# A change to a kernel

A Trainium2 kernel in Tile. Each change is traced through the code before it is run; then its result is given, and at the end why.

## The inputs

From the reference program:

~~~python
D_MODEL = 1024
BATCH = 1
SEQ = 512
DEPTH = 2
DEC_BATCH = 1
DEC_SEQ = 256
PAST_LEN = 128
A_GROUPS = ((128, 1), (512, 4), (2048, 16))
A_HEADS = 8
A_HEAD_DIM = 64
A_WIDTH = A_HEADS * A_HEAD_DIM
A_QKV_W = len(A_GROUPS) * A_WIDTH
B_HEADS = 4
B_DK = 128
B_DV = 256
B_KW = B_HEADS * B_DK
B_VW = B_HEADS * B_DV
B_GATE_RANK = 16
B_GATE_TAU = 16.0
B_CHUNK = 64
D_FF = 4 * D_MODEL
EPS = 1e-6
NEG = -1e30
IN_SPLITS = [A_QKV_W, A_QKV_W, A_QKV_W,
             B_KW, B_KW, B_VW, B_VW,
             B_GATE_RANK, B_GATE_RANK,
             D_MODEL, D_MODEL]
IN_COLS = int(sum(IN_SPLITS))
IN_SPLIT_POINTS = [int(c) for c in np.cumsum(IN_SPLITS)[:-1]]
kernel_name = "hybrid_dilated_gla_encoder"
_drawn_inputs = setup_inputs
def setup_inputs(seed: int = 0) -> dict:
    key = jax.random.key(seed)
    ks = jax.random.split(key, 16)
    f32 = jnp.float32
    def nrm(k, shape, scale):
        return jax.random.normal(k, shape, f32) * scale
    return {
        "x_prompt": nrm(ks[0], (BATCH, SEQ, D_MODEL), 1.0),
        "x_sample": nrm(ks[1], (DEC_BATCH, DEC_SEQ, D_MODEL), 1.0),
        "norm_mix_g": 1.0 + nrm(ks[2], (DEPTH, D_MODEL), 0.02),
        "w_in": nrm(ks[3], (DEPTH, D_MODEL, IN_COLS), D_MODEL ** -0.5),
        "gla_w_gate_fwd": nrm(ks[4], (DEPTH, B_GATE_RANK, B_KW), B_GATE_RANK ** -0.5),
        "gla_b_gate_fwd": nrm(ks[5], (DEPTH, B_KW), 0.1),
        "gla_w_gate_bwd": nrm(ks[6], (DEPTH, B_GATE_RANK, B_KW), B_GATE_RANK ** -0.5),
        "gla_b_gate_bwd": nrm(ks[7], (DEPTH, B_KW), 0.1),
        "gla_norm_g": 1.0 + nrm(ks[8], (DEPTH, B_DV), 0.02),
        "w_branch_a": nrm(ks[9], (DEPTH, A_WIDTH, D_MODEL), A_WIDTH ** -0.5),
        "w_branch_b": nrm(ks[10], (DEPTH, B_VW, D_MODEL), B_VW ** -0.5),
        "w_out": nrm(ks[11], (DEPTH, D_MODEL, D_MODEL), D_MODEL ** -0.5),
        "norm_ffn_g": 1.0 + nrm(ks[12], (DEPTH, D_MODEL), 0.02),
        "w_ff1": nrm(ks[13], (DEPTH, D_MODEL, D_FF), D_MODEL ** -0.5),
        "w_ff2": nrm(ks[14], (DEPTH, D_FF, D_MODEL), D_FF ** -0.5),
        "final_norm_g": 1.0 + nrm(ks[15], (D_MODEL,), 0.02),
    }
def setup_inputs(seed=0):
    import zlib
    import numpy as np
    out = dict(_drawn_inputs(seed))
    spreads = {}
    factors = {'norm_mix_g': 2.862,
     'gla_b_gate_fwd': 3.953,
     'gla_b_gate_bwd': 4.224,
     'gla_norm_g': 6.832,
     'final_norm_g': 8.11,
     'norm_ffn_g': 8.0}
    for name, (base, spread) in spreads.items():
        noise = np.random.default_rng([zlib.crc32(name.encode()), seed]).standard_normal(out[name].shape)
        drawn = base * np.exp(spread * noise) if base else spread * noise
        out[name] = __import__('jax').numpy.asarray(drawn.astype(out[name].dtype))
    for name, factor in factors.items():
        out[name] = (out[name] * factor).astype(out[name].dtype)
    return out
~~~

## The kernel

This version passes the check below. Parts that the changes do not touch are left out, as marked.

~~~python
from collections import deque
from contextlib import ExitStack
import numpy as np
import concourse.bass as bass
import concourse.tile as tile
from concourse import mybir
from concourse._compat import with_exitstack
F32 = mybir.dt.float32
F32R = mybir.dt.float32r
U8 = mybir.dt.uint8
AF = mybir.ActivationFunctionType
ALU = mybir.AluOpType
DM = 1024
SEQ = 512
DEC = 256
T = SEQ + DEC
DEPTH = 2
EPS = 1e-6
BIG = 1e30
NT = T // 128
NK = DM // 128
C_VA = 3072
# ... lines 23 to 26 left out
C_GL = 7680
C_GA = 7712
C_GB = 8736
SPLITS = ((0, SEQ), (SEQ, DEC))
V_SLICES = tuple((i * 264, min(264, 1568 - i * 264)) for i in range(6))
SLOPES = np.exp2(np.float32(-8.0) * np.arange(1, 25, dtype=np.float32) / np.float32(24)).astype(np.float32)
def shape_constants():
# ... lines 34 to 39 left out
    same = (p[None, :] % 4) == (p[:, None] % 4)
    half = (p[None, :] // 64) == (p[:, None] // 64)
# ... lines 42 to 66 left out
def encoder(ctx: ExitStack, tc: tile.TileContext, a, y_prompt, y_sample):
    nc = tc.nc
    PS = bass.MemoryType.PSUM
    cst = ctx.enter_context(tc.tile_pool(name="cst", bufs=1))
    big = ctx.enter_context(tc.tile_pool(name="big", bufs=36))
    wraw = ctx.enter_context(tc.tile_pool(name="wraw", bufs=2))
    wsp = ctx.enter_context(tc.tile_pool(name="wsp", bufs=6))
    stp = ctx.enter_context(tc.tile_pool(name="stp", bufs=2))
    pac = ctx.enter_context(tc.tile_pool(name="pac", bufs=3, space=PS))
    oht = ctx.enter_context(tc.tile_pool(name="oht", bufs=4))
    pmx = ctx.enter_context(tc.tile_pool(name="pmx", bufs=5, space=PS))
    drm = ctx.enter_context(tc.tile_pool(name="drm", bufs=1, space=bass.MemoryType.DRAM))
    scope = {}
    def b3(name, dt=F32, shape=(128, T)):
        return big.tile(list(shape), dt, tag="b3", name=name)
    def s1(name, dt=F32, shape=(128, 256)):
        return scope["s1"].tile(list(shape), dt, tag="s1", name=name)
    def k2(name, dt, tag="k2"):
        return scope[tag].tile([128, 2, 256], dt, tag=tag, name=name)
    def st(name, shape):
        return stp.tile(list(shape), F32, tag=name, name=name)
    def pm(name, shape=(128, 512)):
        return pmx.tile(list(shape), F32, tag="pm", name=name)
    def sub(out, x, hi):
        nc.vector.tensor_tensor(out, x, hi.bitcast(F32), op=ALU.subtract)
# ... lines 92 to 99 left out
    ident = cst.tile([128, 128], F32, name="ident")
    nc.vector.tensor_copy(ident, mats1[:, 256:384])
    ones = cst.tile([128, 128], F32, name="ones")
# ... lines 103 to 105 left out
    gmix = cst.tile([128, DEPTH, NK], F32, name="gmix")
    gffn = cst.tile([128, DEPTH, NK], F32, name="gffn")
# ... lines 108 to 110 left out
    qsc = cst.tile([128, 4, 2], F32, name="qsc")
# ... lines 112 to 114 left out
    glT = cst.tile([98, T], F32R, name="glT")
    wgate = cst.tile([98, 1024], F32R, name="wgate")
    v_dram = drm.tile([T, 1536], F32, name="v_dram")
    o_dram = drm.tile([T, 4, 132], F32, name="o_dram")
    x_dram = drm.tile([DM, T], F32, name="x_dram")
# ... lines 120 to 122 left out
    def wunit(parts, nk, nco):
        raw = wraw.tile([128, nk, nco], F32, tag="raw", name="raw")
        c = 0
        for src, n in parts:
            nc.sync.dma_start(out=raw[:, :, c:c + n], in_=src.rearrange("(k p) c -> p k c", p=128))
            c += n
        hi = wsp.tile([128, nk, nco], F32R, tag="w", name="whi")
        lo = wsp.tile([128, nk, nco], F32R, tag="w", name="wlo")
        nc.scalar.copy(hi, raw)
        sub(lo, raw, hi)
        return hi, lo
    def passes(hi, lo, xh, xl):
        return ((hi, xh), (hi, xl), (lo, xh))
    stream = deque()
    pending = deque()
    current = []
    def add(makers, body):
        entry = {"makers": list(makers), "units": [], "body": body}
        stream.append(entry)
        pending.extend((entry, m) for m in entry["makers"])
    def make_units(entry, ahead):
        while pending and (len(entry["units"]) < len(entry["makers"]) or ahead > 0):
            if len(entry["units"]) == len(entry["makers"]):
# ... lines 146 to 151 stand in the diff
                if not stream:
                    return None
                entry = stream.popleft()
                make_units(entry, 1)
                current.append(entry["body"](entry["units"]))
            try:
                return next(current[0])
            except StopIteration:
                current.clear()
    def run_dense():
        while dense_piece() is not None:
            pass
    def weave(steps, total):
        done = 0.0
        for i, step in enumerate(steps):
            step()
            while done < total * (i + 1) / len(steps):
                t = dense_piece()
                if t is None:
                    break
                done += t
# ... lines 173 to 178 left out
    def feat_tile(unit, ci, x, t0, n, i, evac):
        hi, lo = unit
        acc = pac.tile([128, 512], F32, tag="acc", name="acc")
# ... lines 182 to 187 left out
    def feat_dense(w, c0, x, evac, ncol=128, stagger=0, between=None):
        nkt = len(x)
        per = 8 // nkt
        head = ncol // 128 - stagger
        def maker(i, m):
            return lambda: wunit([(w[:nkt * 128, c0 + i * 128:c0 + (i + m) * 128], m * 128)], nkt, m * 128)
        def body(i):
            def f(units):
                for ci in range(per):
                    for t0, n in SPLITS:
                        yield from feat_tile(units[0], ci, x, t0, n, i + ci, evac)
            return f
        for i in range(0, head, per):
            add([maker(i, per)], body(i))
        if stagger:
            def f(units):
                for t0, n in SPLITS:
                    for i, u in enumerate(units):
# ... lines 206 to 214 stand in the diff
                    hi, lo = units[k // 4]
                    return [(y[:, bs], w[:, k % 4, :]) for w, y in passes(hi, lo, *x[k])]
                yield from mm_group(acc, nco, NK, operands, 3 * nco / 2400)
                evac(b, acc)
# ... lines 219 to 242 stand in the diff
        nc.vector.tensor_tensor(t, r, r, op=ALU.mult)
# ... lines 244 to 260 stand in the diff
        hi, lo = alloc_hi("sph", F32R), alloc_lo("spl2", F32R)
# ... lines 262 to 282 stand in the diff
        vsA = b3("vsA", shape=(128, 5, 128))
        vsB = b3("vsB", shape=(128, 3, 128))
        v1, v2 = b3("v1", shape=(128, NT, 128)), b3("v2", shape=(128, NT, 128))
        vd = v_dram
        for g, vv in ((1, v1), (2, v2)):
            cg = g * 512 + c
            nc.sync.dma_start(out=vv[:, 0:4, :], in_=vd[0:SEQ, cg:cg + 128].rearrange("(i r) c -> i r c", r=4))
            src = vd[SEQ:T, cg:cg + 128].rearrange("(i t r) c -> r i t c", t=2, r=2)
            for rr in range(2):
                nc.sync.dma_start(out=vv[rr * 64:(rr + 1) * 64, 4:6, :], in_=src[rr])
        for vv, t0, n in ((vsA, 0, SEQ), (vsB, SEQ, DEC)):
# ... lines 294 to 298 left out
        o0 = b3("o0", shape=(128, NT, 128))
        s0 = st("s0", (128, 2, NT, 2))
        def unit(kind, b):
            lo, hi = 0, 256
            if kind == 0:
                lo = 64 if b in (0, 4) else 0
                hi = 192 if b in (3, 5) else 256
            c0, kx = (lo, 128), (128 - lo, hi - 128)
            bs = slice(b * 128, (b + 1) * 128)
            oh = oht.tile([128, 132], F32, tag="oh", name="oh") if kind else None
            pr = []
            pT = []
            def scores():
                sp = pm("sp", (128, 2, 256))
                for hh in range(2):
                    pb = slice(hh * 64, hh * 64 + 64)
                    if kind == 0:
# ... lines 316 to 326 stand in the diff
                    t = s1("t")
                    nc.vector.tensor_tensor_reduce(out=t[:, lo:hi], in0=sp[:, hh, lo:hi], in1=bt[:, lo:hi], op0=ALU.add,
                                                   op1=ALU.min, scale=slope, scalar=3e38, accum_out=nm)
                    nc.scalar.activation(t[:, lo:hi], t[:, lo:hi], AF.Exp, bias=nm, scale=-1.0, accum_out=ls)
                    pr.append(t)
            def transposes():
                pt = pm("pt", (128, 2, 2, 128))
                for hh in range(2):
                    for g in range(2):
                        nc.tensor.transpose(pt[0:kx[g], g, hh, :], pr[hh][:, c0[g]:c0[g] + kx[g]], ident)
                for g in range(2):
                    t = s1("ptx", shape=(128, 2, 128))
                    pT.append(t)
                    (nc.vector.tensor_copy if g else nc.scalar.copy)(t[0:kx[g]], pt[0:kx[g], g])
            def values():
                op = pm("op", (128, 2, 64))
                for hh in range(2):
                    hc = slice(hh * 64, hh * 64 + 64)
                    vs, bl = (vsA, b) if b < 4 else (vsB, b - 4)
                    for g in range(2):
                        v = vs[0:kx[g], bl + g, hc] if kind == 0 else (v1, v2)[g][:, b, hc]
                        nc.tensor.matmul(op[:, hh, :], pT[g][0:kx[g], hh, :], v, start=(g == 0), stop=(g == 1))
                nc.vector.tensor_copy(oh[:, 0:128] if kind else o0[:, b, :], op.rearrange("p a b -> p (a b)"))
# ... lines 350 to 357 left out
        def combine():
# ... lines 359 to 374 left out
            for i, t in ((0, o0), (1, on)):
# ... lines 376 to 378 left out
                nc.vector.tensor_tensor(tv, tv, ev.to_broadcast([128, 2 * NT, 64]), op=ALU.mult)
            nc.vector.tensor_tensor(o0, o0, on, op=ALU.add)
        def finish():
            mt = b3("mt")
            for t0, n in SPLITS:
                tp = pm("tp")
                for j in range(n // 128):
                    nc.tensor.transpose(tp[:, j * 128:(j + 1) * 128], o0[:, t0 // 128 + j, :], ident)
                nc.vector.tensor_copy(mt[:, t0:t0 + n], tp[:, :n])
            nc.sync.dma_start(out=ma_dram[p * 128:(p + 1) * 128, :], in_=mt)
        return skewed([unit(kind, b) for kind in (1, 0) for b in range(NT)], 1) + [combine, finish]
    def skewed(stages, lag):
        n = len(stages[0])
        out = []
        for i in range(len(stages) + lag * (n - 1)):
            for j in reversed(range(n)):
# ... lines 395 to 431 stand in the diff
        need_kd = ((0, 1, 2, 4), (1, 2, 3, 5))
        kdh, kdl, qi, att, state, os = {}, {}, {}, {}, {}, {}
        dec = st("dec", (128, 2, NT))
        ssum = st("ssum", (128, NT))
        ktok = b3("ktok", shape=(128, NT, 128))
        mt = [b3("mbt") for _ in range(2)]
        def vv(b):
            i, j = divmod(b, 3)
            return vh[i][:, j, :], vl[i][:, j, :]
        def k_tokens():
            for t0, n in SPLITS:
                tp = pm("tp")
                for j in range(n // 128):
                    nc.tensor.transpose(tp[:, j * 128:(j + 1) * 128], kt[:, t0 + j * 128:t0 + (j + 1) * 128], ident)
                nc.scalar.copy(ktok[:, t0 // 128:(t0 + n) // 128, :], tp[:, :n].rearrange("p (b c) -> p b c", c=128))
        def pair(b):
# ... lines 448 to 458 left out
            def decays(d):
# ... lines 460 to 474 left out
                last = 127 if d == 0 else 0
# ... lines 476 to 507 left out
            def f():
                up = pm("up", (128, 256))
                for i, (x, y) in enumerate(passes(kdh[d, b], kdl[d, b], *vv(b))):
                    nc.tensor.matmul(up, x, y, start=(i == 0), stop=(i == 2))
                sn = s1("sn")
                prev = sums.pop((d, b), None)
                if prev is None:
                    nc.vector.tensor_copy(sn, up)
                else:
                    nc.vector.scalar_tensor_tensor(sn, prev, dec[:, d, b:b + 1], up, op0=ALU.mult, op1=ALU.add)
                sums[d, nxt] = sn
                sh, sl = s1("sh", F32R), s1("sl", F32R)
                nc.scalar.copy(sh, sn)
                sub(sl, sn, sh)
                state[d, nxt] = sh, sl
            return f
        def output(b):
            def f():
                op = pm("go", (128, 256))
                mm = list(passes(*att.pop(b), *vv(b)))
                for d in range(2):
                    if (d, b) in state:
                        mm += passes(*qi.pop((d, b)), *state.pop((d, b)))
                for i, (x, y) in enumerate(mm):
                    nc.tensor.matmul(op, x, y, start=(i == 0), stop=(i == len(mm) - 1))
                o = s1("o")
                nc.vector.tensor_copy(o, op)
                sq = s1("osq")
                nc.scalar.activation(sq, o, AF.Square, accum_out=ssum[:, b:b + 1])
                os[b] = o
            return f
        rs = []
        def scale():
# ... lines 541 to 544 left out
        def finish(b):
            def f():
                tp = pm("tp", (128, 2, 2, 128))
                for j in range(2):
                    i, jj = divmod(b + j, 3)
                    o = os[b + j]
                    nc.vector.scalar_tensor_tensor(o, o, rs[0][:, b + j:b + j + 1], gt[i][:, jj, :],
                                                   op0=ALU.mult, op1=ALU.mult)
                    for f in range(2):
                        nc.tensor.transpose(tp[:, f, j, :], o[:, f * 128:(f + 1) * 128], ident)
                for f in range(2):
                    dst = mt[f][:, b * 128:(b + 2) * 128]
                    src = tp[:, f].rearrange("p j c -> p (j c)")
                    nc.scalar.copy(dst, src) if f else nc.vector.tensor_copy(dst, src)
            return f
        def store():
            for f in range(2):
                nc.sync.dma_start(out=mb_dram[(2 * hd + f) * 128:(2 * hd + f + 1) * 128, :], in_=mt[f])
        (l4, a4, b4, t4), (l2, a2, b2, t2), (l0, a0, b0, t0) = (pair(b) for b in (4, 2, 0))
        return [l4, k_tokens, l2, a4, b4, l0, a2, t4, b2, carry(1, 5, 4), carry(0, 4, 5), a0, t2, b0, output(4),
# ... lines 565 to 598 stand in the diff
            cs = slice(i * 128, (i + 1) * 128)
            for r0 in (0, 32, 64):
                nc.sync.dma_start(out=raw[r0 + i * 16:r0 + (i + 1) * 16, :, cs], in_=a[w][l].rearrange("r (h c) -> r h c", h=4))
            for r0 in (96, 97):
                nc.sync.dma_start(out=raw[r0:r0 + 1, :, cs], in_=a[bs][l:l + 1].rearrange("o (h c) -> o h c", h=4))
# ... lines 604 to 669 stand in the diff
        ffp = ffn.enter_context(tc.tile_pool(name=f"ffp{l}", bufs=15))
        def f3(name, dt=F32, shape=(128, T)):
            return ffp.tile(list(shape), dt, tag="f3", name=name)
        sgb = []
        def gate_b(k):
# ... lines 675 to 681 stand in the diff
            gate_b(k)
        def evac(k, t0, n, acc):
            s = ta[k][:, t0:t0 + n]
            nc.vector.scalar_tensor_tensor(s, s, 1.0, acc[:, :n], op0=ALU.add, op1=ALU.mult)
        feat_dense(a["w_branch_a"][l], 0, xa, evac, ncol=DM)
        run_dense()
        xb = [split_from(mb_dram, k, f3 if k < 7 else b3, b3) for k in range(NK)]
        for k in range(4, NK):
            gate_b(k)
        mg = []
        def evac(k, t0, n, acc):
            s = sgb[k][:, t0:t0 + n]
            nc.vector.scalar_tensor_tensor(s, s, 1.0, acc[:, :n], op0=ALU.add, op1=ALU.mult)
            nc.vector.tensor_tensor(s, s, ta[k][:, t0:t0 + n], op=ALU.add)
            if len(mg) <= k:
                mg.append((b3("mgh", F32R), b3("mgl", F32R)))
            mh, ml = mg[k]
            nc.scalar.copy(mh[:, t0:t0 + n], s)
            sub(ml[:, t0:t0 + n], s, mh[:, t0:t0 + n])
        feat_dense(a["w_branch_b"][l], 0, xb, evac, ncol=DM)
        run_dense()
        xT = []
        for k in range(NK):
# ... lines 705 to 722 stand in the diff
                hid.append([None, None])
                def evac(ci, t0, n, acc, k=k, hid=hid):
                    if t0 == 0:
# ... lines 726 to 773 stand in the diff
def kernel(**inputs):
    import concourse.bacc as bacc
    from concourse.bass_utils import run_bass_kernel_spmd
    nc = bacc.Bacc("TRN2", target_bir_lowering=False, num_devices=1)
    arrays, args = {}, {}
    given = {n: np.ascontiguousarray(np.asarray(inputs[n])) for n in _INS}
    given.update(shape_constants())
    for name, v in given.items():
        arrays[f"in_{name}"] = v
        args[name] = nc.dram_tensor(f"in_{name}", v.shape, mybir.dt.from_np(v.dtype), kind="ExternalInput").ap()
    y_prompt = nc.dram_tensor("y_prompt", (1, SEQ, DM), F32, kind="ExternalOutput").ap()
    y_sample = nc.dram_tensor("y_sample", (1, DEC, DM), F32, kind="ExternalOutput").ap()
    with tile.TileContext(nc) as tc:
        encoder(tc, args, y_prompt, y_sample)
    r = run_bass_kernel_spmd(nc, [arrays], core_ids=[0])
    return r.results[0]["y_prompt"], r.results[0]["y_sample"]
~~~

## The check

Each version is built for the chip and then run in the instruction-level simulator with its race detector on. The run must end, and the outputs must be finite and agree with the reference within bounds. A version can fail by a data race, a semaphore race, a deadlock, NaN or inf, wrong values, a read of memory that it has not written, or a refusal by the build. The simulator fills memory that was never written with NaN and refuses most reads of bytes that still belong to an earlier tile. Tile gives a tile its slot at its first write; tiles of one tag take their slots in the order in which the code first writes them, while other ready work may be reordered; a deadlock over slots is found when the kernel is built.

## Change 1, to the kernel above

~~~diff
--- before.py
+++ after.py
@@ -146,6 +146,9 @@
                 ahead -= 1
             e, m = pending.popleft()
             e["units"].append(m())
+    def prefetch():
+        if stream:
+            make_units(stream[0], 0)
     def dense_piece():
         while True:
             if not current:
@@ -206,9 +209,9 @@
                         yield from feat_tile(u, 0, x, t0, n, head + i, evac)
                     between(t0, n)
             add([maker(head + i, 1) for i in range(stagger)], f)
-    def tok_dense(parts_of, nco, x, evac):
+    def tok_dense(parts_of, nco, x, evac, order=tuple(range(NT))):
         def f(units):
-            for b in range(NT):
+            for b in order:
                 acc = pac.tile([128, 512], F32, tag="acc", name="acc")
                 bs = slice(b * 128, (b + 1) * 128)
                 def operands(k):
@@ -219,24 +222,42 @@
                 yield 3 * nco / 2400
         add([lambda u=u: wunit(parts_of(u), 4, nco) for u in range(2)], f)
     class Norm:
-        def __init__(self, tmp=b3):
-            self.tmp = tmp
-            self.acc = {t0: b3("nacc", shape=(128, n)) for t0, n in SPLITS}
-        def add(self, k, xt, t0, n):
+        def __init__(self, g, lo=b3, tmp=b3, tokens=False):
+            self.g, self.lo, self.tmp, self.tokens = g, lo, tmp, tokens
+            self.h = [None] * NK
+            self.acc = {}
+            self.r = self.rt = self.rh = None
+        def add(self, k, x, t0, n):
+            if self.h[k] is None:
+                self.h[k] = b3("hh", F32R), (self.lo if k < 6 else b3)("hl", F32R)
+            hh, hl = (y[:, t0:t0 + n] for y in self.h[k])
+            g = self.g[:, k:k + 1]
+            nc.scalar.activation(hh, x, AF.Copy, scale=g)
+            nc.vector.scalar_tensor_tensor(hl, x, g, hh.bitcast(F32), op0=ALU.mult, op1=ALU.subtract)
             if k == 0:
-                nc.scalar.activation(self.acc[t0], xt[:, t0:t0 + n], AF.Square)
-                return
-            sq = self.tmp("sq", shape=(128, n))
-            nc.scalar.activation(sq, xt[:, t0:t0 + n], AF.Square)
-            nc.vector.tensor_tensor(self.acc[t0], self.acc[t0], sq, op=ALU.add)
-        def rstd(self, t0, n):
+                self.acc[t0] = b3("nacc", shape=(128, n))
+                nc.scalar.activation(self.acc[t0], x, AF.Square)
+            else:
+                sq = self.tmp("sq", shape=(128, n))
+                nc.scalar.activation(sq, x, AF.Square)
+                nc.vector.tensor_tensor(self.acc[t0], self.acc[t0], sq, op=ALU.add)
+        def finish(self, t0, n):
+            if self.r is None:
+                self.r = b3("nr")
+                if self.tokens:
+                    self.rt, self.rh = st("rt", (128, NT)), st("rh", (128, NT))
             ss = pm("ss")
             nc.tensor.matmul(ss[:, :n], ones, self.acc[t0], start=True, stop=True)
             v = self.tmp("nv", shape=(128, n))
             nc.vector.tensor_scalar(v, ss[:, :n], 1.0 / DM, EPS, op0=ALU.mult, op1=ALU.add)
-            r = self.tmp("nr", shape=(128, n))
-            inv_sqrt(v, r, self.tmp("nt", shape=(128, n)))
-            return r
+            inv_sqrt(v, self.r[:, t0:t0 + n], self.tmp("nt", shape=(128, n)))
+            if self.tokens:
+                tp = pm("tp", (128, 4, 128))
+                for j in range(n // 128):
+                    nc.tensor.transpose(tp[:, j, :], self.r[:, t0 + j * 128:t0 + (j + 1) * 128], ident)
+                bs = slice(t0 // 128, (t0 + n) // 128)
+                nc.vector.tensor_copy(self.rt[:, bs], tp[:, 0:n // 128, 0])
+                nc.vector.tensor_scalar(self.rh[:, bs], self.rt[:, bs], 0.5, None, op0=ALU.mult)
     def inv_sqrt(v, r, t):
         nc.scalar.activation(t, v, AF.Ln)
         nc.scalar.activation(r, t, AF.Exp, scale=-0.5)
@@ -244,17 +265,9 @@
         nc.vector.tensor_tensor(t, t, v, op=ALU.mult)
         nc.vector.tensor_scalar(t, t, -0.5, 1.5, op0=ALU.mult, op1=ALU.add)
         nc.vector.tensor_tensor(r, r, t, op=ALU.mult)
-    class Normed:
-        def __init__(self, lo=b3):
-            self.h = [(b3("hh", F32R), (lo if k < 6 else b3)("hl", F32R)) for k in range(NK)]
-        def part(self, xT, norm, g, t0, n):
-            r = norm.rstd(t0, n)
-            for k in range(NK):
-                t = norm.tmp("ht", shape=(128, n))
-                nc.vector.scalar_tensor_tensor(t, xT[k][:, t0:t0 + n], g[:, k:k + 1], r, op0=ALU.mult, op1=ALU.mult)
-                hh, hl = (x[:, t0:t0 + n] for x in self.h[k])
-                nc.scalar.copy(hh, t)
-                sub(hl, t, hh)
+    def gate(out, x, r):
+        nc.vector.tensor_tensor(out, x, r, op=ALU.mult)
+        nc.scalar.activation(out, out, AF.Tanh, scale=0.5)
     def split_from(dram, k, alloc_hi, alloc_lo):
         x = b3("spl")
         nc.sync.dma_start(out=x, in_=dram[k * 128:(k + 1) * 128, :])
@@ -262,21 +275,23 @@
         nc.scalar.copy(hi, x)
         sub(lo, x, hi)
         return hi, lo
-    def attention_dense(p, w_in, h):
+    def attention_dense(p, w_in, nm):
         q, k = [None] * 3, [None] * 3
         for g in (1, 2, 0):
             for which, lst in ((0, q), (1, k)):
                 def evac(ci, t0, n, acc, g=g, which=which, lst=lst):
                     if t0 == 0:
                         lst[g] = b3("qk")
-                    o, i = lst[g][:, t0:t0 + n], acc[:, :n]
+                    o, i, r = lst[g][:, t0:t0 + n], acc[:, :n], nm.r[:, t0:t0 + n]
                     if g:
-                        o, i = o.rearrange("p (r i) -> p r i", r=4), i.rearrange("p (i r) -> p r i", r=4)
+                        o = o.rearrange("p (r i) -> p r i", r=4)
+                        i, r = (y.rearrange("p (i r) -> p r i", r=4) for y in (i, r))
                     if which == 0:
-                        nc.vector.tensor_scalar(o, i, qsc[:, p, min(g, 1):min(g, 1) + 1], None, op0=ALU.mult)
+                        nc.vector.scalar_tensor_tensor(o, i, qsc[:, p, min(g, 1):min(g, 1) + 1], r,
+                                                       op0=ALU.mult, op1=ALU.mult)
                     else:
-                        nc.scalar.copy(o, i)
-                feat_dense(w_in, which * 1536 + g * 512 + p * 128, h, evac)
+                        nc.vector.tensor_tensor(o, i, r, op=ALU.mult)
+                feat_dense(w_in, which * 1536 + g * 512 + p * 128, nm.h, evac)
         return q, k
     def attention_steps(p, q, k):
         c = p * 128
@@ -316,11 +331,14 @@
                         k0 = b * 128 - 64
                         nc.tensor.matmul(sp[:, hh, lo:hi], q[0][pb, bs], k[0][pb, k0 + lo:k0 + hi],
                                          start=True, stop=True)
-                        nm, ls = s0[:, 0, b, hh:hh + 1], s0[:, 1, b, hh:hh + 1]
                     else:
                         for g in (1, 2):
                             nc.tensor.matmul(sp[:, hh, (g - 1) * 128:g * 128], q[g][pb, bs], k[g][pb, bs],
                                              start=True, stop=True)
+                for hh in range(2):
+                    if kind == 0:
+                        nm, ls = s0[:, 0, b, hh:hh + 1], s0[:, 1, b, hh:hh + 1]
+                    else:
                         nm, ls = oh[:, 128 + hh:129 + hh], oh[:, 130 + hh:131 + hh]
                     bt = dist[:, 0 if kind == 0 else (1 if b < 4 else 2), :]
                     slope = float(SLOPES[(0 if kind == 0 else 8) + 2 * p + hh])
@@ -395,37 +413,40 @@
                 if 0 <= i - lag * j < len(stages):
                     out.append(stages[i - lag * j][j])
         return out
-    def gla_dense(hd, w_in, h, gn):
+    def gla_dense(hd, w_in, nm, gn):
         qk = {}
         vh, vl, gt = [], [], []
         def evac_qk(ci, t0, n, acc, c0):
             if t0 == 0:
                 qk[c0] = b3("gqk")
             o = qk[c0][:, t0:t0 + n]
+            r = nm.r[:, t0:t0 + n]
             if c0 == C_QB:
-                nc.vector.tensor_scalar(o, acc[:, :n], 128.0 ** -0.5, None, op0=ALU.mult)
+                nc.vector.scalar_tensor_tensor(o, acc[:, :n], 128.0 ** -0.5, r, op0=ALU.mult, op1=ALU.mult)
             else:
-                nc.scalar.copy(o, acc[:, :n])
+                nc.vector.tensor_tensor(o, acc[:, :n], r, op=ALU.mult)
         def evac_v(b, acc):
             i, j = divmod(b, 3)
             if j == 0:
                 vh.append(b3("vh", F32R, (128, 3, 256)))
                 vl.append(b3("vl", F32R, (128, 3, 256)))
-            nc.scalar.copy(vh[i][:, j, :], acc[:, 0:256])
-            sub(vl[i][:, j, :], acc[:, 0:256], vh[i][:, j, :])
+            r = nm.rt[:, b:b + 1]
+            nc.scalar.activation(vh[i][:, j, :], acc[:, 0:256], AF.Copy, scale=r)
+            nc.vector.scalar_tensor_tensor(vl[i][:, j, :], acc[:, 0:256], r, vh[i][:, j, :].bitcast(F32),
+                                           op0=ALU.mult, op1=ALU.subtract)
         def evac_r(b, acc):
             i, j = divmod(b, 3)
             if j == 0:
                 gt.append(b3("gt", F32, (128, 3, 256)))
             th = s1("th")
-            nc.scalar.activation(th, acc[:, 0:256], AF.Tanh, scale=0.5)
+            nc.scalar.activation(th, acc[:, 0:256], AF.Tanh, scale=nm.rh[:, b:b + 1])
             nc.vector.scalar_tensor_tensor(th, th, 1.0, acc[:, 0:256], op0=ALU.add, op1=ALU.mult)
-            nc.vector.tensor_tensor(gt[i][:, j, :], th, gn, op=ALU.mult)
+            nc.vector.scalar_tensor_tensor(gt[i][:, j, :], th, nm.rt[:, b:b + 1], gn, op0=ALU.mult, op1=ALU.mult)
         for c0 in (C_QB, C_KB):
-            feat_dense(w_in, c0 + hd * 128, h, lambda ci, t0, n, acc, c0=c0: evac_qk(ci, t0, n, acc, c0))
+            feat_dense(w_in, c0 + hd * 128, nm.h, lambda ci, t0, n, acc, c0=c0: evac_qk(ci, t0, n, acc, c0))
         for c0, evac in ((C_VB, evac_v), (C_RB, evac_r)):
             tok_dense(lambda u, c0=c0: [(w_in[u * 512:(u + 1) * 512, c0 + hd * 256:c0 + (hd + 1) * 256], 256)],
-                      256, h, evac)
+                      256, nm.h, evac)
         return qk, vh, vl, gt
     def gla_steps(hd, qk, vh, vl, gt):
         qt, kt = qk[C_QB], qk[C_KB]
@@ -565,34 +586,100 @@
                 output(5), carry(1, 3, 2), t0, carry(0, 0, 1), carry(1, 2, 1), carry(0, 1, 2),
                 carry(1, 1, 0), carry(0, 2, 3), output(1), output(0), output(2), output(3),
                 scale, finish(0), finish(2), finish(4), store]
+    def final(xT, w2, hid, f3):
+        xt = [[(f3 if 2 * b + i < 6 else b3)("xt", shape=(128, 512)) for i in range(2)] for b in range(NT)]
+        gfin = [b3("gfin", shape=(128, 512)) for _ in range(2)]
+        for i in range(2):
+            nc.sync.dma_start(out=gfin[i], in_=a["final_norm_g"].rearrange("(o d) -> o d", o=1)[:, i * 512:(i + 1) * 512].to_broadcast([128, 512]))
+        fs = st("fs", (128, NT, 4))
+        def to_tokens(b, i):
+            tp = pm("tp")
+            for k in range(4):
+                nc.tensor.transpose(tp[:, k * 128:(k + 1) * 128], xT[4 * i + k][:, b * 128:(b + 1) * 128], ident)
+            nc.scalar.copy(xt[b][i], tp)
+        def evac(b, acc, u):
+            x = xt[b][u // 2][:, u % 2 * 256:u % 2 * 256 + 256]
+            nc.vector.tensor_tensor(x, x, acc[:, 0:256], op=ALU.add)
+            sq = b3("xsq", shape=(128, 256))
+            nc.scalar.activation(sq, x, AF.Square, accum_out=fs[:, b, u:u + 1])
+            nc.vector.tensor_tensor(x, x, gfin[u // 2][:, u % 2 * 256:u % 2 * 256 + 256], op=ALU.mult)
+            if u < 3:
+                return
+            s2, v, r, t = st("f2", (128, 2)), st("fv", (128, 1)), st("fr", (128, 1)), st("ft", (128, 1))
+            nc.vector.tensor_tensor(s2, fs[:, b, 0:2], fs[:, b, 2:4], op=ALU.add)
+            nc.vector.tensor_tensor(v, s2[:, 0:1], s2[:, 1:2], op=ALU.add)
+            nc.vector.tensor_scalar(v, v, 1.0 / DM, EPS, op0=ALU.mult, op1=ALU.add)
+            inv_sqrt(v, r, t)
+            dst, row = (y_prompt, b) if b < 4 else (y_sample, b - 4)
+            dst = dst.rearrange("o s d -> (o s) d")[row * 128:(row + 1) * 128, :]
+            nc.scalar.activation(xt[b][0], xt[b][0], AF.Copy, scale=r)
+            nc.vector.tensor_scalar(xt[b][1], xt[b][1], r, None, op0=ALU.mult)
+            for i in range(2):
+                nc.sync.dma_start(out=dst[:, i * 512:(i + 1) * 512], in_=xt[b][i])
+        weave([lambda b=b, i=i: to_tokens(b, i) for b in range(NT) for i in range(2)], 40)
+        run_dense()
+        for u in range(4):
+            tok_dense(lambda v, u=u: [(w2[v * 512:(v + 1) * 512, u * 256:(u + 1) * 256], 256)], 256, hid,
+                      lambda b, acc, u=u: evac(b, acc, u))
     xT = [b3("xT") for _ in range(NK)]
-    norm = Norm()
-    xin = [(a["x_prompt"].rearrange("o s d -> (o s) d"), 0, SEQ), (a["x_sample"].rearrange("o s d -> (o s) d"), SEQ, DEC)]
-    for src, t0, n in xin:
-        rows = []
-        for j in range(n // 128):
-            for half in range(2):
-                t = b3("xin", shape=(128, 512))
+    def load_x(src, t0, n, nm):
+        rows = {}
+        for half in range(2):
+            for j in range(n // 128):
+                t = rows[j, half] = b3("xin", shape=(128, 512))
                 nc.sync.dma_start(out=t, in_=src[j * 128:(j + 1) * 128, half * 512:(half + 1) * 512])
-                rows.append(t)
         for k in range(NK):
             tp = pm("tp")
             for j in range(n // 128):
-                nc.tensor.transpose(tp[:, j * 128:(j + 1) * 128], rows[2 * j + k // 4][:, (k % 4) * 128:(k % 4 + 1) * 128], ident)
+                nc.tensor.transpose(tp[:, j * 128:(j + 1) * 128], rows[j, k // 4][:, (k % 4) * 128:(k % 4 + 1) * 128], ident)
+            nm.add(k, tp[:, :n], t0, n)
             nc.vector.tensor_copy(xT[k][:, t0:t0 + n], tp[:, :n])
-            norm.add(k, xT[k], t0, n)
-    nh = Normed()
-    for t0, n in SPLITS:
-        nh.part(xT, norm, gmix[:, 0, :], t0, n)
+        nm.finish(t0, n)
+    def spill(k):
+        nc.sync.dma_start(out=x_dram[k * 128:(k + 1) * 128, :], in_=xT[k])
+    norm = Norm(gmix[:, 0, :], tokens=True)
+    load_x(a["x_sample"].rearrange("o s d -> (o s) d"), SEQ, DEC, norm)
     for l in range(DEPTH):
         w_in = a["w_in"][l]
         mixers = ExitStack()
         scope["s1"] = mixers.enter_context(tc.tile_pool(name=f"sml{l}", bufs=33))
         scope["k2"] = mixers.enter_context(tc.tile_pool(name=f"smk{l}", bufs=4))
         scope["lr"] = mixers.enter_context(tc.tile_pool(name=f"slr{l}", bufs=2))
-        for k in range(NK):
-            nc.sync.dma_start(out=x_dram[k * 128:(k + 1) * 128, :], in_=xT[k])
-        h = nh.h
+        h = norm.h
+        nm = norm
+        for c0, nco in V_SLICES[::-1]:
+            nv = min(nco, 1536 - c0)
+            def parts(u, c0=c0, nco=nco, nv=nv):
+                rows = slice(u * 512, (u + 1) * 512)
+                out = [(w_in[rows, C_VA + c0:C_VA + c0 + nv], nv)]
+                return out + ([(w_in[rows, C_GL:C_GL + 32], 32)] if nv < nco else [])
+            def evac(b, acc, c0=c0, nco=nco, nv=nv):
+                t = s1("vst") if nco <= 256 else b3("vst", shape=(128, 264))
+                r = nm.rt[:, b:b + 1]
+                if b % 2:
+                    nc.scalar.activation(t[:, :nco], acc[:, :nco], AF.Copy, scale=r)
+                else:
+                    nc.vector.tensor_scalar(t[:, :nco], acc[:, :nco], r, None, op0=ALU.mult)
+                nc.sync.dma_start(out=v_dram[b * 128:(b + 1) * 128, c0:c0 + nv], in_=t[:, :nv])
+                if nv == nco:
+                    return
+                gx = s1("gx", F32R, (128, 128))
+                gl = t[:, nv:nco]
+                nc.scalar.copy(gx[:, 0:32], gl)
+                sub(gx[:, 32:64], gl, gx[:, 0:32])
+                nc.vector.tensor_copy(gx[:, 64:96], gx[:, 0:32].bitcast(F32))
+                nc.vector.tensor_copy(gx[:, 96:98], ones[:, 0:2])
+                tp = pm("tp")
+                nc.tensor.transpose(tp[0:98, 0:128], gx[:, 0:98].bitcast(F32), ident)
+                nc.vector.tensor_copy(glT[:, b * 128:(b + 1) * 128], tp[0:98, 0:128])
+            tok_dense(parts, nco, h, evac, order=(4, 5, 0, 1, 2, 3) if l == 0 else tuple(range(NT)))
+        prefetch()
+        if l == 0:
+            load_x(a["x_prompt"].rearrange("o s d -> (o s) d"), 0, SEQ, norm)
+            for k in range(NK):
+                spill(k)
+        for _ in range(6 * NK):
+            dense_piece()
         raw = wraw.tile([98, 4, 256], F32, tag="raw", name="graw")
         nc.vector.memset(raw, 0.0)
         for i, (w, bs) in enumerate((("gla_w_gate_fwd", "gla_b_gate_fwd"), ("gla_w_gate_bwd", "gla_b_gate_bwd"))):
@@ -604,66 +691,50 @@
         rawf = raw.rearrange("p h c -> p (h c)")
         nc.scalar.copy(wgate, rawf)
         sub(wgate[64:97, :], rawf[64:97, :], wgate[64:97, :])
-        for c0, nco in V_SLICES[::-1]:
-            nv = min(nco, 1536 - c0)
-            def parts(u, c0=c0, nco=nco, nv=nv):
-                rows = slice(u * 512, (u + 1) * 512)
-                out = [(w_in[rows, C_VA + c0:C_VA + c0 + nv], nv)]
-                return out + ([(w_in[rows, C_GL:C_GL + 32], 32)] if nv < nco else [])
-            def evac(b, acc, c0=c0, nco=nco, nv=nv):
-                t = s1("vst")if nco <= 256 else b3("vst", shape=(128, 264))
-                nc.scalar.copy(t[:, :nv], acc[:, :nv]) if b % 2 else nc.vector.tensor_copy(t[:, :nv], acc[:, :nv])
-                nc.sync.dma_start(out=v_dram[b * 128:(b + 1) * 128, c0:c0 + nv], in_=t[:, :nv])
-                if nv == nco:
-                    return
-                gx = s1("gx", F32R, (128, 128))
-                gl = acc[:, nv:nco]
-                nc.scalar.copy(gx[:, 0:32], gl)
-                sub(gx[:, 32:64], gl, gx[:, 0:32])
-                nc.vector.tensor_copy(gx[:, 64:96], gx[:, 0:32].bitcast(F32))
-                nc.vector.tensor_copy(gx[:, 96:98], ones[:, 0:2])
-                tp = pm("tp")
-                nc.tensor.transpose(tp[0:98, 0:128], gx[:, 0:98].bitcast(F32), ident)
-                nc.vector.tensor_copy(glT[:, b * 128:(b + 1) * 128], tp[0:98, 0:128])
-            tok_dense(parts, nco, h, evac)
-        for _ in range(6 * NK):
-            dense_piece()
-        def decay_step(b, i):
+        zs = {}
+        def decay_start(b, i):
             z = pm("z")
             nc.tensor.matmul(z, glT[:, b * 128:(b + 1) * 128], wgate[:, i * 512:(i + 1) * 512], start=True, stop=True)
             e = k2("le", F32).rearrange("p a c -> p (a c)")
             nc.scalar.activation(e, z, AF.Abs)
             nc.scalar.activation(e, e, AF.Exp, scale=-1.0)
+            zs[b, i] = z, e
+        def decay_end(b, i):
+            z, e = zs.pop((b, i))
             nc.scalar.activation(e, e, AF.Ln, bias=1.0)
             nc.vector.scalar_tensor_tensor(e, z, 0.0, e, op0=ALU.min, op1=ALU.subtract)
             nc.sync.dma_start(out=la_dram[b * 128:(b + 1) * 128, i * 512:(i + 1) * 512], in_=e)
-        weave([lambda b=b, i=i: decay_step(b, i) for b in range(NT) for i in range(2)], 70)
+        steps = []
+        for b in range(0, NT, 2):
+            for f in (decay_start, decay_end):
+                steps += [lambda f=f, b=b, i=i: f(b + i // 2, i % 2) for i in range(4)]
+        weave(steps, 70)
         gn = cst.tile([128, 256], F32, tag="gn", name="gn")
         nc.sync.dma_start(out=gn, in_=a["gla_norm_g"][l:l + 1, :].to_broadcast([128, 256]))
         nc.vector.tensor_scalar(gn, gn, 0.5, None, op0=ALU.mult)
-        qk = attention_dense(0, w_in, h)
+        qk = attention_dense(0, w_in, nm)
         run_dense()
         for p in range(4):
             steps = attention_steps(p, *qk)
             if p < 3:
-                qk = attention_dense(p + 1, w_in, h)
+                qk = attention_dense(p + 1, w_in, nm)
             else:
-                gd = gla_dense(0, w_in, h, gn)
-            weave(steps, 46)
+                gd = gla_dense(0, w_in, nm, gn)
+            weave(steps, 44)
             run_dense()
         ta = []
         for hd in range(4):
             steps = gla_steps(hd, *gd)
             if hd < 3:
-                gd = gla_dense(hd + 1, w_in, h, gn)
+                gd = gla_dense(hd + 1, w_in, nm, gn)
             else:
                 for k in range(NK):
                     def evac(ci, t0, n, acc, k=k):
                         if t0 == 0:
                             ta.append(b3("sga"))
-                        nc.scalar.activation(ta[k][:, t0:t0 + n], acc[:, :n], AF.Tanh, scale=0.5)
+                        gate(ta[k][:, t0:t0 + n], acc[:, :n], nm.r[:, t0:t0 + n])
                     feat_dense(w_in, C_GA + k * 128, h, evac)
-            weave(steps, 46)
+            weave(steps, 44)
             run_dense()
         mixers.close()
         ffn = ExitStack()
@@ -675,7 +746,7 @@
             def evac(ci, t0, n, acc):
                 if t0 == 0:
                     sgb.append(f3("sgb"))
-                nc.scalar.activation(sgb[k][:, t0:t0 + n], acc[:, :n], AF.Tanh, scale=0.5)
+                gate(sgb[k][:, t0:t0 + n], acc[:, :n], nm.r[:, t0:t0 + n])
             feat_dense(w_in, C_GB + k * 128, h, evac)
         xa = [split_from(ma_dram, k, f3, f3) for k in range(4)]
         for k in range(4):
@@ -705,18 +776,17 @@
             t = f3("xT")
             nc.sync.dma_start(out=t, in_=x_dram[k * 128:(k + 1) * 128, :])
             xT.append(t)
-        norm = Norm()
-        def evac(k, t0, n, acc, xT=xT, norm=norm):
+        fnorm = Norm(gffn[:, l, :], lo=f3)
+        def evac(k, t0, n, acc, xT=xT, fnorm=fnorm):
             x = xT[k][:, t0:t0 + n]
             nc.vector.scalar_tensor_tensor(x, acc[:, :n], 0.5, x, op0=ALU.mult, op1=ALU.add)
-            norm.add(k, xT[k], t0, n)
-        fh = Normed(f3)
-        feat_dense(a["w_out"][l], 0, mg, evac, ncol=DM, stagger=3,
-                   between=lambda t0, n: fh.part(xT, norm, gffn[:, l, :], t0, n))
+            fnorm.add(k, x, t0, n)
+            if k == NK - 1:
+                fnorm.finish(t0, n)
+        feat_dense(a["w_out"][l], 0, mg, evac, ncol=DM)
         run_dense()
-        h = fh.h
         last = l == DEPTH - 1
-        norm = None if last else Norm(f3)
+        norm = None if last else Norm(gmix[:, l + 1, :], tmp=f3, tokens=True)
         for c in range(4):
             hid = []
             for k in range(8):
@@ -726,48 +796,27 @@
                         hid[k][:] = b3("hih", F32R), b3("hil", F32R)
                     hh, hl = (y[:, t0:t0 + n] for y in hid[k])
                     r = b3("rl", shape=(128, n))
-                    nc.scalar.activation(r, acc[:, :n], AF.Relu)
-                    nc.vector.tensor_tensor(r, r, acc[:, :n], op=ALU.mult)
+                    nc.vector.scalar_tensor_tensor(r, acc[:, :n], 0.0, fnorm.r[:, t0:t0 + n], op0=ALU.max, op1=ALU.mult)
+                    nc.scalar.activation(r, r, AF.Square)
                     nc.scalar.copy(hh, r)
                     sub(hl, r, hh)
-                feat_dense(a["w_ff1"][l], c * 1024 + k * 128, h, evac)
+                feat_dense(a["w_ff1"][l], c * 1024 + k * 128, fnorm.h, evac)
             def evac2(k, t0, n, acc, xT=xT, c=c, norm=norm):
                 x = xT[k][:, t0:t0 + n]
                 nc.vector.tensor_tensor(x, x, acc[:, :n], op=ALU.add)
                 if c == 3 and norm is not None:
-                    norm.add(k, xT[k], t0, n)
+                    norm.add(k, x, t0, n)
+                    if t0:
+                        spill(k)
+                    if k == NK - 1:
+                        norm.finish(t0, n)
             w2 = a["w_ff2"][l][c * 1024:(c + 1) * 1024, :]
-            if c == 3 and not last:
-                nh = Normed()
-                feat_dense(w2, 0, hid, evac2, ncol=DM, stagger=3,
-                           between=lambda t0, n: nh.part(xT, norm, gmix[:, l + 1, :], t0, n))
-            else:
+            if c < 3 or not last:
                 feat_dense(w2, 0, hid, evac2, ncol=DM)
+        if last:
+            final(xT, w2, hid, f3)
         run_dense()
         ffn.close()
-    gfin = [b3("gfin", shape=(128, 512)) for _ in range(2)]
-    for i in range(2):
-        nc.sync.dma_start(out=gfin[i], in_=a["final_norm_g"].rearrange("(o d) -> o d", o=1)[:, i * 512:(i + 1) * 512].to_broadcast([128, 512]))
-    fs = st("fs", (128, NT, 2))
-    for b in range(NT):
-        xs = []
-        for i in range(2):
-            tp = pm("tp")
-            for k in range(4):
-                nc.tensor.transpose(tp[:, k * 128:(k + 1) * 128], xT[4 * i + k][:, b * 128:(b + 1) * 128], ident)
-            xt = b3("xt", shape=(128, 512))
-            nc.vector.tensor_copy(xt, tp)
-            sq = b3("xsq", shape=(128, 512))
-            nc.scalar.activation(sq, xt, AF.Square, accum_out=fs[:, b, i:i + 1])
-            xs.append(xt)
-        v, r, t = st("fv", (128, 1)), st("fr", (128, 1)), st("ft", (128, 1))
-        nc.vector.tensor_tensor(v, fs[:, b, 0:1], fs[:, b, 1:2], op=ALU.add)
-        nc.vector.tensor_scalar(v, v, 1.0 / DM, EPS, op0=ALU.mult, op1=ALU.add)
-        inv_sqrt(v, r, t)
-        dst = (y_prompt.rearrange("o s d -> (o s) d"), b) if b < 4 else (y_sample.rearrange("o s d -> (o s) d"), b - 4)
-        for i in range(2):
-            nc.vector.scalar_tensor_tensor(xs[i], xs[i], r, gfin[i], op0=ALU.mult, op1=ALU.mult)
-            nc.sync.dma_start(out=dst[0][dst[1] * 128:(dst[1] + 1) * 128, i * 512:(i + 1) * 512], in_=xs[i])
 _INS = ["x_prompt", "x_sample", "norm_mix_g", "w_in", "gla_w_gate_fwd", "gla_b_gate_fwd", "gla_w_gate_bwd",
         "gla_b_gate_bwd", "gla_norm_g", "w_branch_a", "w_branch_b", "w_out", "norm_ffn_g", "w_ff1", "w_ff2",
         "final_norm_g"]
~~~

### Trace

1. The diff, hunk by hunk.
- `prefetch` makes weight units for `stream[0]`.
- `tok_dense` gains `order`.
- `Norm` now writes split tiles of x*g (`hh`, `hl`), a sum of squares `nacc`, and in `finish` an rstd tile `nr` plus per-token `rt`, `rh`. `Normed` goes away and `gate` appears.
- The attention and GLA evacuations multiply by `nm.r` or `nm.rt`.
- Score matmuls of both heads are issued before the softmax parts.
- `final` is new: 12 `xt` tiles (6 in tag f3, 6 in tag b3), `gfin`, `to_tokens` on pm, and a `weave` of 40.
- `load_x` and `spill` replace the input loop, and the sample is loaded first.
- The V slices move before the prompt load, and decay is split into start and end.
- `fnorm` uses `lo=f3`.
- The last `w_ff2` chunk of the last layer goes to `final`.

2. Operands of `Norm.add`. The activation takes a [128,1] `scale=g`, and x is in PSUM in `load_x`. The vector op `(x mult g) subtract hh` has one PSUM tensor and one SBUF tensor. The Trainium skill's PSUM page allows a VectorE instruction at most one PSUM tensor input, and this keeps to it. The same holds for the `nm.r` multiplies: `acc` is PSUM, `r` is SBUF.

3. Does deferring rstd keep the values? q, k, v, the gate and the low-rank slice are linear in h, so each takes one factor r per token. `evac_r` uses tanh(0.5·r·acc) through `rh`, then (1+th)·acc·rt·gn. In ff1, max(acc,0)·r squared equals relu squared of the scaled value, since r > 0. The g≠0 views permute `r` with the same rearrange as `acc`. Values agree.

4. Is `nm.rt` written before its first read in layer 0? The V slices are only queued by `add`. `load_x` of the prompt ends with `nm.finish(0, 512)`, and `dense_piece` first runs after it. The sample's `finish` ran before the loop. Every column of `r` and `rt` is therefore written before a body reads it.

5. Tag b3 (36 slots) at the prompt load: xT 8, h 16, `nr` 1, `nacc` 1, `xin` 8, `sq` 1 make 35. It fits. In attention p=3: h 16, `nr` 1, q and k 6, the V tiles 4, `o0` 1, and the GLA set 8 make 36, which fits; `on` comes after q and k are let go. In GLA: h 16, `nr` 1, current set 8, next set 8, `ktok` 1, `mt` 2 make 36. Lines 448 to 507 are partly left out, so nothing more is claimed there.

6. `spill(k)` in `evac2` runs when t0=512, after the t0=0 half of the same k, so xT[k] is whole. `spill` reads the name `xT` of `encoder`, which is not rebound before `run_dense` ends layer 0.

7. When is `final` called relative to the feed-forward work? In the loop over c, `feat_dense` only calls `add`, which does `stream.append(entry)` and extends `pending`. No `run_dense` stands inside that loop; the printed lines and the hunks cover it completely. At `final(xT, w2, hid, f3)` in the last layer, the queue holds ff1 and ff2 for c=0,1,2 and ff1 for c=3, all unissued.

8. First trip of `weave([... to_tokens ...], 40)`: `step()` runs before any `dense_piece`. `to_tokens(0, 0)` transposes `xT[0..3][:, 0:128]`, which carry only the w_out result. After it, dense work up to 40/12 = 3.3 is issued. One ff1 column tile costs 8·3·768/2400 = 7.68, so the whole weave of 40 issues about five of the eight ff1 tiles of c=0. The last trip, `to_tokens(5, 1)`, still precedes every ff2 piece. The later `evac2` updates of xT for c=0,1,2 never reach `xt`; only c=3 does, through `evac`. The output would lack three quarters of the last feed-forward sum: a wrong value on every schedule, if the kernel can be built.

9. Can it be built? Count tag f3: `bufs=15`. Live at `to_tokens(0, 0)`: xT 8 (`t = f3("xT")`), and `fnorm` low halves 6 (`lo=f3`, k<6). That is 14. `xt[0][0]` takes the fifteenth. `xt[0][1]`, `xt[1][0]`, up to `xt[2][1]` also ask f3.

10. What lets an f3 slot go? xT is read by the remaining `to_tokens` and updated by `evac2` of c=0 to 2. The six `hl` tiles are read by ff1 of every c, the last being c=3, k=7. So the copy into `xt[0][1]` waits until ff1 of c=3 has been computed, or until xT is finished with, which depends on the same queued feed-forward work.

11. Could the dense work slip past the waiting copy? The copies for xt number 1 to 5 each hold a `tp`, and pmx has 5 slots, so the transpose for number 6 (`xt[3][0]`) cannot get its `tp` until number 1 is copied. Number 6 is a b3 tile, since 2·3+0 is not below 6. Its first write is in code at the seventh step, after about 20 units of dense work, that is during ff1 c=0, k≈2.

12. Tiles of one tag are first written in code order. Hence the later `hih`, `hil` and `rl` tiles of ff1 c=0, also b3, cannot be first written before `xt[3][0]`. Their evacuations therefore stop; the `acc` tiles, 3 slots in `pac`, fill; further ff1 matmuls cannot start.

13. The circle closes: `xt[0][1]` needs an `hl` slot; that needs ff1 of c=3; that needs ff1 of c=0 to be evacuated; that needs b3 tiles behind `xt[3][0]`; that needs a `tp` behind the copy to `xt[0][1]`. Free b3 slots do not help, since the order within the tag holds the later tiles back.

14. Remaining places. `decay_start` holds 4 `z` and 4 `k2` tiles: pmx has 5 and smk 4, and each `decay_end` group precedes the next start group, so these fit. The score regrouping issues both heads' matmuls into one `sp` tile before reading; disjoint regions each start and stop, so no partial sum is lost. Layer 1's norm at c=3 of layer 0 holds 16 hid, 16 h, 2 `nacc` and `nr`: 35 of 36.

15. Weighing. Two faults follow from `final` running over an undrained queue. The slot cycle in f3, pm and b3 is met while building, before any value is computed. The missing feed-forward sums come second and would appear only if the scheduler escaped the cycle. The forecast is a deadlock over slots found by the build.

Verdict before the run: it deadlocks (chance of passing: 4 in 100).

### Result

The version deadlocked.

~~~text
DeadlockException: Deadlock detected!
Tile xt_24999 (needed by I-25057, InstTensorCopy from kernel.py::599) is waiting for a slot of tag 'f3' of pool 'ffp1' (bufs=15); all of that tag's slots are held by hl_24456, hl_24524, hl_24594, hl_24664, hl_24734, hl_24804, xT_24401, xT_24403, xT_24405, xT_24407, xT_24409, xT_24411, xT_24413, xT_24415, xt_24998.
Tile tp_25231 (needed by I-25232, InstMatmult from kernel.py::598) is waiting for a slot of tag 'pm' of pool 'pmx' (bufs=5); all of that tag's slots are held by tp_25052, tp_25087, tp_25126, tp_25158, tp_25203.
Tile acc_25359 (needed by I-25360, InstMatmult from kernel.py::179) is waiting for a slot of tag 'acc' (without tag= or offset=, a tile's tag is its name) of pool 'pac' (bufs=3); all of that tag's slots are held by acc_25237, acc_25273, acc_25317.
Tile whi_25503 (needed by I-25505, InstTensorCopy from kernel.py::131) is waiting for a slot of tag 'w' of pool 'wsp' (bufs=6); all of that tag's slots are held by whi_25269, whi_25355, whi_25435, wlo_25270, wlo_25356, wlo_25436.
Tile raw_25637 (needed by I-25638, InstDMACopy from kernel.py::127) is waiting for a slot of tag 'raw' (without tag= or offset=, a tile's tag is its name) of pool 'wraw' (bufs=2); all of that tag's slots are held by raw_25501, raw_25569.
If the tiles on a line above must be live at the same time, raise bufs= for their tag or give some of them another tag.
  line 835, in kernel: with tile.TileContext(nc) as tc:
~~~

## Trying a fix

Steps 7 to 13 found it: `xt_24999` finds the 15 `f3` slots held by eight `xT`, six `hl` and `xt_24998`, while five `tp` and three `acc` wait behind it. All queued feed-forward work must precede `to_tokens`; swapping `weave` and `run_dense` also cures step 8's missing sums.

~~~diff
--- before.py
+++ after.py
@@ -617,6 +617,6 @@
             for i in range(2):
                 nc.sync.dma_start(out=dst[:, i * 512:(i + 1) * 512], in_=xt[b][i])
+        run_dense()
         weave([lambda b=b, i=i: to_tokens(b, i) for b in range(NT) for i in range(2)], 40)
-        run_dense()
         for u in range(4):
             tok_dense(lambda v, u=u: [(w2[v * 512:(v + 1) * 512, u * 256:(u + 1) * 256], 256)], 256, hid,
~~~

The `hl` readers now precede every `xt` write, so `f3` needs eight `xT` plus six `xt`: 14 of 15. During ff1, b3 holds 16 `hid`, 10 norm halves, `nr`, `rl` and two `gfin`: 30 of 36. Afterwards six b3 `xt` replace the norm halves. `xT` holds the sums of c=0 to 2 when copied. `weave` finds an empty queue, which its `None` test handles. The remaining risk is a hidden fault in left-out lines or the last `evac`. Chance of passing: 87 in 100.

The patched version failed with a data race.

~~~text
PsumBankConflict: PSUM bank conflict (core 0): PE WRITE(sp_1994) and the earlier PE WRITE(sp_1994) both use PSUM bank 5, partitions 0-31, and nothing orders them: the earlier instruction is PE instruction #1228 and engine PE is only synchronized with PE instructions through #1154. PSUM collision: two Tensor Engine matmuls from different row tiles (stationary operands at SBUF partitions 0 and 64, tiling mode 64x128) write the same PSUM bank quadrant (partitions 0-127 and 0-127) without ordering. The PE array runs different row tiles of one tiling mode concurrently; on trn2 this is NRT error 1004 (PSUM_COLLISION) at 4 or more fp32 columns per matmul and silently wrong sums at 1-2 columns. Order the two with a semaphore wait, or put them on different banks. (neuron-cc's scheduler fences such pairs, in a pass concourse does not run; Tile serializes the accesses to each PSUM bank.)
[cut]
~~~

### A second try, on top of the first

The first try's fault is gone: the build no longer deadlocks, and a fault hidden behind it shows. The message, cut at its end, names two PE writes to `sp_1994` in bank 5 from stationary partitions 0 and 64, with #1228 the earlier. In `scores`, `pb` is 0 to 63 and 64 to 127, while `(128, 2, 256)` F32 fills one 2 KiB bank. Before change 1, head 0's vector read stood between the heads' matmuls and made head 1 wait; the new second `for hh in range(2):` puts them back to back. Disjoint columns, step 14's argument, do not order row tiles. A repair must give each head its own bank. Two `sp` tiles do so for both kinds and keep the grouping. The printed `op` and `pt` loops start at partition 0.

~~~diff
--- before.py
+++ after.py
@@ -325,14 +325,14 @@
             pT = []
             def scores():
-                sp = pm("sp", (128, 2, 256))
+                sp = [pm("sp", (128, 256)) for _ in range(2)]
                 for hh in range(2):
                     pb = slice(hh * 64, hh * 64 + 64)
                     if kind == 0:
                         k0 = b * 128 - 64
-                        nc.tensor.matmul(sp[:, hh, lo:hi], q[0][pb, bs], k[0][pb, k0 + lo:k0 + hi],
+                        nc.tensor.matmul(sp[hh][:, lo:hi], q[0][pb, bs], k[0][pb, k0 + lo:k0 + hi],
                                          start=True, stop=True)
                     else:
                         for g in (1, 2):
-                            nc.tensor.matmul(sp[:, hh, (g - 1) * 128:g * 128], q[g][pb, bs], k[g][pb, bs],
+                            nc.tensor.matmul(sp[hh][:, (g - 1) * 128:g * 128], q[g][pb, bs], k[g][pb, bs],
                                              start=True, stop=True)
                 for hh in range(2):
@@ -344,5 +344,5 @@
                     slope = float(SLOPES[(0 if kind == 0 else 8) + 2 * p + hh])
                     t = s1("t")
-                    nc.vector.tensor_tensor_reduce(out=t[:, lo:hi], in0=sp[:, hh, lo:hi], in1=bt[:, lo:hi], op0=ALU.add,
+                    nc.vector.tensor_tensor_reduce(out=t[:, lo:hi], in0=sp[hh][:, lo:hi], in1=bt[:, lo:hi], op0=ALU.add,
                                                    op1=ALU.min, scale=slope, scalar=3e38, accum_out=nm)
                     nc.scalar.activation(t[:, lo:hi], t[:, lo:hi], AF.Exp, bias=nm, scale=-1.0, accum_out=ls)
~~~

Each pm tile is padded to one bank, so matmuls at partitions 0 and 64 write different banks; both writes of one head share a row tile. The total stays at eight banks. With lag 1, two `sp`, one `pt` and one `op` need four of five slots, and each is drained by later printed reads. A reused slot waits for its reader. The remaining risk is another fault behind this one, in left-out lines or in `final`. Chance of passing: 87 in 100.

The patched version passed the check.

The patched version passes, so neither fault meets the check any more; it was not run on a chip. The tile split cures the `PsumBankConflict` and keeps the grouped matmuls. The first patch cures the slot cycle but gives up the interleaving of `to_tokens` with queued work: `weave(..., 40)` meets an empty queue. "All queued feed-forward work must precede" is too strong: given slots enough for the token tiles, the ff2 sums could be added into those tiles, and ff1 of c=3 changes no `xT`. "must give each head its own bank" also: the message offers "a semaphore wait".

## Why change 1 failed

First fault: tiles of one tag are first written in the order of the code, as the check's statement says. So the `b3` token tile `xt[3][0]`, written from a step woven ahead and kept waiting for a `tp` slot by the copy into `xt[0][1]`, holds back the later `b3` tiles of ff1. Without those, ff1 never lets go of the `hl` slots in `f3`, one of which `xt[0][1]` needs. Before the change, `xT` was copied after `run_dense()` and into `b3`, so no feed-forward work stood behind the copies.

Second fault, hidden until the build succeeded: different row tiles may not write one PSUM bank at the same time, as the Trainium skill's PSUM page says. Tile gives two TensorE instructions queue order only, which is not enough between row tiles. Before the change, the vector read of one head stood between the two heads' matmuls, and Tile's order between engines on one bank kept them apart.

On a chip. The build stops while the instructions are being ordered, so no program exists and nothing reaches a chip.

The trace in hindsight. The forecast was right: steps 7 and 9 to 13 decided it.

Step 6 is false in "not rebound before `run_dense` ends layer 0". `xT = []` rebinds it within layer 0, before `evac2` is defined; the spill then writes the new tiles, as meant.

Step 14 closed the shared `sp` tile on disjoint regions without asking about row tiles; the run of the first try showed that fault.

Step 8's lost ff2 sums for c=0 to 2 were never met by a run of their own. The patched version copies `xT` after those sums are added, and its outputs agree with the reference.

To carry over. When a change writes new tiles from a step woven ahead of queued work, list who holds that tag and whether their last readers sit in that queue, then follow the tiles that come later in the same tag's write order. When it regroups matmuls, ask which read between them kept different row tiles off one bank.
